# Reworked tail of the experts phase: final norms split over ACT, Pool and DVE, with new row shares for the first and last pairs

A Trainium2 kernel in raw Bass, reviewed for correctness before it was run.

## The reference

~~~python
import math
import jax, jax.numpy as jnp
from jax import lax
import numpy as np
D_MODEL = 1024
BATCH = 1
SEQ = 1024
DEPTH = 1
CHUNK = 64
POOL_WIDTH = 512
POOL_WINDOWS = (2, 4, 8, 16)
POOL_GROUPS = len(POOL_WINDOWS)
POOL_GROUP_DIM = POOL_WIDTH // POOL_GROUPS
HEAD_DIM = 64
N_Q_HEADS = 8
N_KV_HEADS = 2
GQA_GROUP = N_Q_HEADS // N_KV_HEADS
WINDOW = 128
WINDOW_CHUNKS = WINDOW // CHUNK
ROPE_THETA = 500000.0
ROT_DIM = HEAD_DIM // 4
Q_WIDTH = N_Q_HEADS * HEAD_DIM
KV_WIDTH = N_KV_HEADS * HEAD_DIM
IN_WIDTH = POOL_WIDTH + Q_WIDTH + 2 * KV_WIDTH + 2 * D_MODEL
SPLITS = (POOL_WIDTH,
          POOL_WIDTH + Q_WIDTH,
          POOL_WIDTH + Q_WIDTH + KV_WIDTH,
          POOL_WIDTH + Q_WIDTH + 2 * KV_WIDTH,
          POOL_WIDTH + Q_WIDTH + 2 * KV_WIDTH + D_MODEL)
PEER_HEADS = 8
PEER_QDIM = 256
PEER_HALF = PEER_QDIM // 2
N_KEYS = 128
N_EXPERTS = N_KEYS * N_KEYS
PEER_TOPK = 16
PEER_BLOCK = 128
EPS = 1e-6
kernel_name = "chunk_causal_pool_swa_peer_hybrid"
def rms_norm(x, g):
    xf = x.astype(jnp.float32)
    r = lax.rsqrt(jnp.mean(xf * xf, axis=-1, keepdims=True) + EPS)
    return (xf * r * g.astype(jnp.float32)).astype(x.dtype)
def rope_tables(seq):
    pos = jnp.arange(seq, dtype=jnp.float32)
    inv = ROPE_THETA ** (-jnp.arange(0, ROT_DIM, 2, dtype=jnp.float32) / ROT_DIM)
    ang = pos[:, None] * inv[None, :]
    return jnp.cos(ang)[:, None, :], jnp.sin(ang)[:, None, :]
def apply_partial_rope(t, cos, sin):
    tf = t.astype(jnp.float32)
    half = ROT_DIM // 2
    r1, r2, rest = tf[..., :half], tf[..., half:ROT_DIM], tf[..., ROT_DIM:]
    out = jnp.concatenate([r1 * cos - r2 * sin, r2 * cos + r1 * sin, rest], axis=-1)
    return out.astype(t.dtype)
def pool_mixer(p, w_grp, scale):
    B, S, _ = p.shape
    pf = p.astype(jnp.float32)
    cs = jnp.concatenate([jnp.zeros((B, 1, POOL_WIDTH), jnp.float32),
                          jnp.cumsum(pf, axis=1)], axis=1)
    t = jnp.arange(S)
    outs = []
    for g, w in enumerate(POOL_WINDOWS):
        sl = slice(g * POOL_GROUP_DIM, (g + 1) * POOL_GROUP_DIM)
        c = cs[..., sl]
        lo = jnp.maximum(t + 1 - w, 0)
        cnt = (t + 1 - lo).astype(jnp.float32)[None, :, None]
        mean = (c[:, t + 1] - c[:, lo]) / cnt
        pooled = (mean - pf[..., sl]).astype(p.dtype)
        outs.append(jnp.einsum('bsc,cd->bsd', pooled, w_grp[g]))
    return jnp.concatenate(outs, axis=-1) * scale
def window_attention(q, k, v, sinks):
    B, S = q.shape[:2]
    n_c = S // CHUNK
    qc = q.reshape(B, n_c, CHUNK, N_KV_HEADS, GQA_GROUP, HEAD_DIM)
    kc = k.reshape(B, n_c, CHUNK, N_KV_HEADS, HEAD_DIM)
    vc = v.reshape(B, n_c, CHUNK, N_KV_HEADS, HEAD_DIM)
    pad = ((0, 0), (1, 0), (0, 0), (0, 0), (0, 0))
    kb = jnp.concatenate([jnp.pad(kc[:, :-1], pad), kc], axis=2)
    vb = jnp.concatenate([jnp.pad(vc[:, :-1], pad), vc], axis=2)
    scores = jnp.einsum('bcqhgd,bckhd->bchgqk', qc, kb).astype(jnp.float32)
    scores = scores * (1.0 / math.sqrt(HEAD_DIM))
    key_slot = jnp.arange(WINDOW_CHUNKS * CHUNK)
    valid = (key_slot[None, :] >= CHUNK) | (jnp.arange(n_c)[:, None] > 0)
    scores = jnp.where(valid[None, :, None, None, None, :], scores, -1e30)
    sink = sinks.astype(jnp.float32).reshape(N_KV_HEADS, GQA_GROUP)
    sink = jnp.broadcast_to(sink[None, None, :, :, None, None], scores.shape[:-1] + (1,))
    probs = jax.nn.softmax(jnp.concatenate([scores, sink], axis=-1), axis=-1)[..., :-1]
    out = jnp.einsum('bchgqk,bckhd->bcqhgd', probs.astype(v.dtype), vb)
    return out.reshape(B, S, Q_WIDTH)
def peer_layer(h, w_q, keys_1, keys_2, expert_down, expert_up):
    B, S, D = h.shape
    T = B * S
    ht = h.reshape(T, D)
    q = (ht @ w_q).reshape(T, PEER_HEADS, PEER_QDIM)
    s1 = jnp.einsum('thd,kd->thk', q[..., :PEER_HALF], keys_1).astype(jnp.float32)
    s2 = jnp.einsum('thd,kd->thk', q[..., PEER_HALF:], keys_2).astype(jnp.float32)
    v1, i1 = lax.top_k(s1, PEER_TOPK)
    v2, i2 = lax.top_k(s2, PEER_TOPK)
    cand = (v1[..., :, None] + v2[..., None, :]).reshape(T, PEER_HEADS, PEER_TOPK * PEER_TOPK)
    vals, ci = lax.top_k(cand, PEER_TOPK)
    e_idx = (jnp.take_along_axis(i1, ci // PEER_TOPK, axis=-1) * N_KEYS
             + jnp.take_along_axis(i2, ci % PEER_TOPK, axis=-1))
    gates = jax.nn.softmax(vals, axis=-1)
    n_blk = T // PEER_BLOCK
    def block(args):
        hb, eb, gb = args
        u = jnp.take(expert_down, eb, axis=0)
        act = jax.nn.gelu(jnp.einsum('td,thkd->thk', hb, u).astype(jnp.float32))
        wv = (gb * act).astype(expert_up.dtype)
        vv = jnp.take(expert_up, eb, axis=0)
        return jnp.einsum('thk,thkd->td', wv, vv)
    y = lax.map(block, (ht.reshape(n_blk, PEER_BLOCK, D),
                        e_idx.reshape(n_blk, PEER_BLOCK, PEER_HEADS, PEER_TOPK),
                        gates.reshape(n_blk, PEER_BLOCK, PEER_HEADS, PEER_TOPK)))
    return y.reshape(B, S, D).astype(h.dtype)
def setup_inputs(seed: int = 0) -> dict:
    key = jax.random.key(seed)
    ks = jax.random.split(key, 17)
    f32 = jnp.float32
    n = lambda k, shape: jax.random.normal(k, shape, f32)
    return {
        "x": n(ks[0], (BATCH, SEQ, D_MODEL)),
        "g_mix": 1.0 + 0.02 * n(ks[1], (DEPTH, D_MODEL)),
        "w_in": n(ks[2], (DEPTH, D_MODEL, IN_WIDTH)) * D_MODEL ** -0.5,
        "w_pool_grp": n(ks[3], (DEPTH, POOL_GROUPS, POOL_GROUP_DIM, POOL_GROUP_DIM)) * POOL_GROUP_DIM ** -0.5,
        "pool_scale": 1.0 + 0.02 * n(ks[4], (DEPTH, POOL_WIDTH)),
        "attn_sinks": 0.5 * n(ks[5], (DEPTH, N_Q_HEADS)),
        "w_branch_pool": n(ks[6], (DEPTH, POOL_WIDTH, D_MODEL)) * POOL_WIDTH ** -0.5,
        "w_branch_attn": n(ks[7], (DEPTH, Q_WIDTH, D_MODEL)) * Q_WIDTH ** -0.5,
        "w_out": n(ks[8], (DEPTH, D_MODEL, D_MODEL)) * D_MODEL ** -0.5,
        "g_ffn": 1.0 + 0.02 * n(ks[9], (DEPTH, D_MODEL)),
        "w_peer_q": n(ks[10], (DEPTH, D_MODEL, PEER_HEADS * PEER_QDIM)) * D_MODEL ** -0.5,
        "peer_keys_1": n(ks[11], (DEPTH, N_KEYS, PEER_HALF)) * PEER_HALF ** -0.5,
        "peer_keys_2": n(ks[12], (DEPTH, N_KEYS, PEER_HALF)) * PEER_HALF ** -0.5,
        "expert_down": n(ks[13], (DEPTH, N_EXPERTS, D_MODEL)) * D_MODEL ** -0.5,
        "expert_up": n(ks[14], (DEPTH, N_EXPERTS, D_MODEL)) * PEER_HEADS ** -0.5,
        "g_final": 1.0 + 0.02 * n(ks[15], (D_MODEL,)),
    }
def reference(x, g_mix, w_in, w_pool_grp, pool_scale, attn_sinks, w_branch_pool,
              w_branch_attn, w_out, g_ffn, w_peer_q, peer_keys_1, peer_keys_2,
              expert_down, expert_up, g_final):
    B, S, _ = x.shape
    cos, sin = rope_tables(S)
    for l in range(DEPTH):
        h = rms_norm(x, g_mix[l])
        z = h @ w_in[l]
        p, q, k, v, gate_pool, gate_attn = jnp.split(z, SPLITS, axis=-1)
        q = apply_partial_rope(q.reshape(B, S, N_Q_HEADS, HEAD_DIM), cos, sin)
        k = apply_partial_rope(k.reshape(B, S, N_KV_HEADS, HEAD_DIM), cos, sin)
        v = v.reshape(B, S, N_KV_HEADS, HEAD_DIM)
        y_pool = pool_mixer(p, w_pool_grp[l], pool_scale[l]) @ w_branch_pool[l]
        y_attn = window_attention(q, k, v, attn_sinks[l]) @ w_branch_attn[l]
        merged = jax.nn.sigmoid(gate_pool) * y_pool + jax.nn.sigmoid(gate_attn) * y_attn
        x = x + merged @ w_out[l]
        x = x + peer_layer(rms_norm(x, g_ffn[l]), w_peer_q[l], peer_keys_1[l],
                           peer_keys_2[l], expert_down[l], expert_up[l])
    return rms_norm(x, g_final)
_drawn_inputs = setup_inputs
def setup_inputs(seed=0):
    import zlib
    import numpy as np
    out = dict(_drawn_inputs(seed))
    spreads = {}
    factors = {'g_mix': 2.83, 'pool_scale': 9.47, 'attn_sinks': 64.0, 'g_final': 23.536, 'g_ffn': 22.391}
    for name, (base, spread) in spreads.items():
        noise = np.random.default_rng([zlib.crc32(name.encode()), seed]).standard_normal(out[name].shape)
        drawn = base * np.exp(spread * noise) if base else spread * noise
        out[name] = __import__('jax').numpy.asarray(drawn.astype(out[name].dtype))
    for name, factor in factors.items():
        out[name] = (out[name] * factor).astype(out[name].dtype)
    return out
~~~

## The kernel before

This version passed the check below.

Parts that the change does not touch are left out, as marked.

~~~python
from contextlib import ExitStack
import concourse.bass as bass
from concourse import mybir
import numpy as np
P = 128
D = 1024
KD = D // P
T = 1024
TG = 512
NG = T // TG
TT = TG // P
NBLK = T // P
POOL_W = 512
NPOOL = 4
PAD = 16
NH = 8
HD = 64
CH = 64
WK = CH + P
PH = 8
NK = 128
NPAIR = NK // 2
TOPK = 16
NSEL = PH * TOPK
EPS = 1e-6
DB = 3
ND = NBLK - DB
DT = ND * P
LEAD = (TT - DB) * P
DENSE = [*range(TT, NBLK), *range(DB, TT)]
SPLIT = ((0, 2), (2, ND))
HALF_ROW = TOPK // 2
NCAND = TOPK + (HALF_ROW - 1) * HALF_ROW + HALF_ROW
NEG_BIG = -3.4028234e38
NBANK = 8
RING = 3
# ... lines 37 to 40 left out
ALU = mybir.AluOpType
ACT = mybir.ActivationFunctionType
AX = mybir.AxisListType
TILES = ([("p", j) for j in range(NPOOL)] + [("k",), ("v",)] + [("q", j) for j in range(4)]
# ... lines 45 to 47 left out
NTILE = len(TILES)
TILE = {tile: i for i, tile in enumerate(TILES)}
C_IDENT = 0
C_PERM = C_IDENT + P
C_IOTA = C_PERM + P
NCONST = C_IOTA + P
NMASK = P + 4 * WK
V_GMIX, V_GFFN, V_PSCALE = 0, KD, 2 * KD
V_SINK = V_PSCALE + NPOOL
NVEC = V_SINK + NH
R_COS, R_SIN, R_CNT = 0, TG, 2 * TG
NROPE = R_CNT + NPOOL * PAD
PRE = list(range(4, NPAIR, 10))
NPRE = 2 * len(PRE)
LAST = NG * NTILE + NPRE
EARLY = [("gp", 0), ("ga", 0), ("gp", 1), ("ga", 1)]
EARLY_BEHIND = {0: EARLY[2], 2: EARLY[3]}
LATE = {0: 4, 2: 5, 4: 6, 6: 7}
FIRST_LATE = min(LATE.values())
# ... lines 67 to 93 left out
JOBS = mixer_jobs()
NORMS = [(g, n) for g in range(NG) for n in range(2)]
ROOTS = {norm: ((0,), (1,), (2,), (3,)) for norm in NORMS}
ROOTS[0, 0] = ((0, 1), (2, 3))
ROOTS[1, 0] = ((0, 1, 2, 3),)
SCALES = {norm: ("dve", "dve", "act", "both") for norm in NORMS}
# ... lines 100 to 107 left out
SPLIT_OUT = KD - RING
NJ = len(JOBS)
NJ += -NJ % NBANK
def mixer(nc, io, scr):
    with ExitStack() as ctx:
# ... lines 113 to 124 left out
        def sem(name):
            return ctx.enter_context(nc.semaphore(name))
        banks = [ctx.enter_context(nc.psum_tensor(f"bank{i}", [P, 512], F32)) for i in range(NBANK)]
# ... lines 128 to 576 left out
        def _(act):
# ... lines 578 to 631 left out
            for g in range(NG):
# ... lines 633 to 635 left out
                for j in range(NPOOL):
                    wait_job(act, g, "p", j)
                    if g and j == 0:
                        act.wait_ge(carried, 3 * g)
                    nc.scalar.activation(pT[:, j, PAD:], bank("p", j)[:], ACT.Copy).then_inc(p_ready, 1)
                    after("p", j)
                keep_raw(g, 0, "k")
                after("k")
                wait_job(act, g, "v")
                nc.scalar.activation(q4[:, 3], bank("v")[:], ACT.Copy).then_inc(vT_kept, 1)
                after("v")
                for j in range(4):
                    keep_raw(g, 1 + j, "q", j)
                    after("q", j)
                    if j == 0:
                        wait_job(act, g, "vT")
                        nc.scalar.activation(v[:, 1:1 + TT].rearrange("p t c -> p (t c)"), bank("vT")[:],
                                             ACT.Copy).then_inc(v_ready, 1)
                def expon(t):
                    act.wait_ge(m_ready, g * TT + t + 1)
# ... lines 656 to 663 left out
                    for hd in range(NH):
                        src = bank("sc", t, hd // 2)[:, hd % 2 * WK:(hd % 2 + 1) * WK]
                        nc.scalar.activation(pr_of(t, hd // 4)[:, hd % 4, CH:], src, ACT.Exp, bias=negm[:, hd:hd + 1], scale=HD ** -0.5,
                                             accum_out=rs[t % 2][:, hd:hd + 1]).then_inc(exp_ready, 1)
                def keep_early(t):
                    wait_job(act, g, *EARLY[t])
                    nc.scalar.activation(sg[:, t // 2, t % 2], bank(*EARLY[t])[:], ACT.Copy).then_inc(early_kept, 1)
                    after(*EARLY[t])
                keep_early(0)
# ... lines 673 to 675 left out
                for t in range(TT):
                    wait_job(act, g, "grp", t)
                    nc.scalar.activation(ypT[:, t], bank("grp", t)[:], ACT.Copy,
                                         scale=vecs[:, V_PSCALE + t:V_PSCALE + t + 1]).then_inc(yp_ready, 1)
                    wait_job(act, g, "pv", t)
                    nc.scalar.activation(yaT[:, :, t * P:(t + 1) * P],
                                         bank("pv", t)[:].rearrange("p (j c) -> p j c", j=4), ACT.Copy).then_inc(yaT_ready, 1)
                    if t + 2 < TT:
                        expon(t + 2)
                    if t in EARLY_BEHIND:
                        keep_early(EARLY.index(EARLY_BEHIND[t]))
                def merge_high(m):
                    act.wait_ge(merged, g * KD + m + 1)
                    if m == KD // 2:
                        act.wait_ge(pooled_ready, (g + 1) * NPOOL)
                        if g + 1 < NG:
                            act.wait_ge(carried, 3 * g + 3)
                    nc.scalar.activation(mhi(m), sg[:, m % 2, 0], ACT.Copy).then_inc(m_high, 1)
                for m in range(KD):
                    for i, n in enumerate(("gp", "ga")):
# ... lines 696 to 713 left out
                for t in range(TT):
                    act.wait_ge(x2_ready, g * 2 * TT + 2 * t + 2)
                    squares(t, h[:, t]).then_inc(ssq_ready, 1)
                    root(g, 1, (t,))
                    if t == 2:
# ... lines 719 to 724 left out
                def keep_q(n):
                    wait_job(act, g, "pq", n)
                    if n >= 4:
                        wait_job(act, g, "ss", n - 4)
                    nc.scalar.activation(qd[:, n % 4], bank("pq", n)[:], ACT.Copy).then_inc(qd_ready, 1)
                    after("pq", n)
                more = g + 1 < NG
                keep_q(0)
                for n in range(2 * PH):
# ... lines 734 to 738 left out
                    nc.scalar.activation(s12[n // 4][:, n // 2 % 2, n % 2].rearrange("p t c -> p (t c)"), bank("ss", n)[:],
                                         ACT.Copy).then_inc(ss_ready, 1)
                    if more and n == 7:
                        for t in range(TT):
                            act.wait_ge(x_in[t], 16 * (g + 2))
                            ins = squares(t, junk[t][:])
                        ins.then_inc(ssq_ready, 1)
                    if more and n == 11:
                        root(g + 1, 0, range(TT))
                    if more and n >= 12:
                        scaled(g + 1, 0, n - 12)
                    if not more and n == 7:
                        act.wait_ge(lead_in, 64)
                        nc.scalar.activation(hT[:, :, TT], x[:, 0].rearrange("p (k n) -> p k n", k=KD),
                                             ACT.Copy).then_inc(lead_high, 1)
                if more:
                    turned(g + 1, 0)
# ... lines 756 to 765 left out
            for n in range(0, 3 * DT, 512):
                act.wait_ge(sel_turned, n // 512 + 1)
                size = min(512, 3 * DT - n)
                nc.scalar.activation(flat[:, n:n + size], banks[n // 512][:, 0:size], ACT.Copy).then_inc(sel_kept, 1)
        @block.gpsimd
        def _(pool):
# ... lines 772 to 783 left out
            def pool_mean(g, j):
# ... lines 785 to 793 left out
                link(nc.gpsimd.tensor_scalar(src[:, PAD:], src[:, PAD:], 1.0 / (2 << j), None, ALU.mult))
                nc.gpsimd.tensor_tensor(pooled[:, j], src[:, PAD:], pT[:, j, PAD:], ALU.subtract).then_inc(pooled_ready, 1)
                pool.wait_ge(pooled_ready, g * NPOOL + j + 1)
            def choose(g, hd, i):
# ... lines 798 to 817 left out
                link(nc.gpsimd.tensor_tensor(scaled, scaled, sel[:, 1, :, cols], ALU.add))
                nc.gpsimd.tensor_copy(eidx[:, :, cols], scaled).then_inc(chosen, 1)
                pool.wait_ge(chosen, g * PH + hd + 1)
            def keep_choice(g):
# ... lines 822 to 829 left out
            nc.gpsimd.memset(kT[:, 0:CH], 0.0)
            nc.gpsimd.memset(v[:, 0], 0.0).then_inc(zeroed, 1)
            pool.wait_ge(rinv_ready, roots_until(0, 0, 1))
            nc.gpsimd.tensor_scalar(h[:, 1], x[:, 1], rinv[:, 1:2], None, ALU.mult).then_inc(h_by["pool"], 1)
            for g in range(NG):
                first = g * NTILE
# ... lines 836 to 851 left out
                for m in range(KD):
# ... lines 853 to 860 left out
                    if m == 1 and g + 1 < NG:
                        wait_job(pool, g, "pv", TT - 1)
                        nc.gpsimd.tensor_copy(carry[:], pT[:, :, TG:TG + PAD]).then_inc(carried, 1)
                        nc.gpsimd.tensor_copy(kT[:, 0:CH], kT[:, TG:TG + CH]).then_inc(carried, 1)
                        nc.gpsimd.tensor_copy(v[:, 0], v[:, TT]).then_inc(carried, 1)
                if g:
                    through("out", 4)
# ... lines 868 to 883 left out
                else:
# ... lines 885 to 889 left out
                    pool.wait_ge(h32_out, 16)
                    nc.gpsimd.memset(pr[:, :, 0:CH], 0.0).then_inc(zeroed, 1)
        @block.vector
        def _(dve):
# ... lines 894 to 901 left out
            def linked():
                dve.wait_ge(dve_own, own[0])
            def norm_start(g, n, of):
                dve.wait_ge(ssq_ready, roots_until(g, n, of[0]))
                at = slice(of[0], of[-1] + 1)
                nc.vector.tensor_scalar(var[:, at], ssq[:, at], 1.0 / D, EPS, ALU.mult, ALU.add).then_inc(var_ready, 1)
            def norm_end(g, n, of):
                dve.wait_ge(std_ready, roots_until(g, n, of[0]))
                at = slice(of[0], of[-1] + 1)
                link(nc.vector.reciprocal(rinv[:, at], std[:, at]))
                link(nc.vector.tensor_tensor(tmp[:, at], rinv[:, at], rinv[:, at], ALU.mult))
                link(nc.vector.tensor_tensor(tmp[:, at], tmp[:, at], var[:, at], ALU.mult))
                link(nc.vector.tensor_scalar(tmp[:, at], tmp[:, at], -0.5, 1.5, ALU.mult, ALU.add))
                nc.vector.tensor_tensor(rinv[:, at], rinv[:, at], tmp[:, at], ALU.mult).then_inc(rinv_ready, 1)
            def scaled(g, n, t):
                dve.wait_ge(rinv_ready, roots_until(g, n, t))
                ds = part_scaled("dve", g, n, t)
                nc.vector.tensor_scalar(h[:, t, ds], x[:, t, ds], rinv[:, t:t + 1], None, ALU.mult).then_inc(h_by["dve"], 1)
            def turned_low(g, n, k):
                job = ("xT2" if n else "xT", k)
# ... lines 922 to 983 left out
            def last_choice():
# ... lines 985 to 989 left out
                nc.vector.tensor_tensor(sel[:, 1, :, (PH - 1) * TOPK:].unsqueeze(3), hit[:, :, :, 0:1], hit[:, :, :, 1:2],
                                        ALU.add).then_inc(last_chosen, 1)
            def gates_of(g):
                by_head = gate[:].rearrange("p t (h k) -> p t h k", h=PH)
# ... lines 994 to 1011 left out
            for g in range(NG):
# ... lines 1013 to 1018 left out
                for i in range(5):
# ... lines 1020 to 1023 left out
                    to = q4[:, i - 1] if i else kT[:, CH:]
                    nc.vector.tensor_tensor(to, rot[:, 0], rot[:, 1], ALU.add).then_inc(roped, 1)
                    dve.wait_ge(roped, g * 5 + i + 1)
                sink = vecs[:, V_SINK:V_SINK + NH]
# ... lines 1028 to 1072 left out
                for m in range(KD):
# ... lines 1074 to 1077 left out
                    linked()
                    nc.vector.tensor_tensor(sg[:, m % 2, 0], sg[:, m % 2, 0], sg[:, m % 2, 1], ALU.add).then_inc(merged, 1)
                    dve.wait_ge(m_high, g * KD + m + 1)
                    nc.vector.tensor_tensor(mlo[:, m], sg[:, m % 2, 0], mhi(m).bitcast(F32), ALU.subtract).then_inc(m_low, 1)
# ... lines 1082 to 1095 left out
                for t in range(TT):
                    if t:
                        finish_norm(t - 1)
                    for n in range(2):
                        wait_job(dve, g, "xo", t, n)
                        part = x[:, t, n * 512:(n + 1) * 512]
                        nc.vector.tensor_tensor(part, part, bank("xo", t, n)[:], ALU.add).then_inc(x2_ready, 1)
                    norm_start(g, 1, (t,))
                finish_norm(TT - 1)
# ... lines 1105 to 1117 left out
                for hd in range(PH):
                    if more and hd == 2:
                        norm_start(g + 1, 0, range(TT))
                    if more and hd == 3:
                        dve.wait_ge(h2_ready, DB)
                        norm_end(g + 1, 0, range(TT))
                    if more and hd == FIRST_LATE:
# ... lines 1125 to 1134 left out
TC = 64
NTC = DT // TC
QUADS = TC // 4
SOON = 8
SPLIT_AHEAD = 16
def gate_table(nc, io, scr, kept, late):
    ROH = 4
    NQUAD = NTC * QUADS
    const, cols = kept["const"], kept["cols"]
    chunk_out, first_out = late["chunk_out"], late["first_out"]
    with ExitStack() as ctx:
        def sem(name):
            return ctx.enter_context(nc.semaphore(name))
# ... lines 1148 to 1150 left out
        banks = [ctx.enter_context(nc.psum_tensor(f"tbank{i}", [P, 512], F32)) for i in range(ROH)]
        iota = ctx.enter_context(nc.psum_tensor("tiota", [P, P], F32))[:]
# ... lines 1153 to 1178 left out
        def _(act):
            nc.scalar.activation(iota, const[:, C_IOTA:C_IOTA + P], ACT.Copy).then_inc(iota_ready, 1)
            for u in range(NQUAD):
                c, t = u // QUADS, u % QUADS * 4
                if t == 0 and c >= 2:
                    act.wait_ge(chunk_out[c % 2], 16 * (c // 2))
                if u + SPLIT_AHEAD == NQUAD:
                    act.wait_ge(late["tdown_in"][0], 16)
                    nc.scalar.activation(late["tdown_hi"][:, 0], late["tdown"][:, 0], ACT.Copy).then_inc(late["down_high"], 1)
                act.wait_ge(quad_done, u + 1)
                nc.scalar.activation(out[:, c % 2].rearrange("p q e t -> p t (q e)")[:, t:t + 4],
                                     banks[u % ROH][:].rearrange("p (t i) -> p t i", t=4), ACT.Copy).then_inc(quad_kept, 1)
        @block.vector
        def _(dve):
# ... lines 1193 to 1200 left out
        def _(pool):
            for u in range(NQUAD):
                pool.wait_ge(hot_ready, u + 1)
                of = cols[:, 2, 4 * u:4 * u + 4]
                nc.gpsimd.tensor_tensor(hot[:, u % ROH, 0], hot[:, u % ROH, 0], of.unsqueeze(2).to_broadcast([P, 4, P]),
                                        ALU.mult).then_inc(hot_weighed, 1)
            pool.wait_ge(late["down_high"], 1)
            nc.gpsimd.tensor_tensor(late["tdown_lo"][:, 0], late["tdown"][:, 0], late["tdown_hi"][:, 0].bitcast(F32),
                                    ALU.subtract).then_inc(late["down_low"], 1)
RU = 8
ROWS = [(kind, b, k) for b in range(DB) for kind in ("dot", "up")
        for k in range(NSEL)]
NROW = len(ROWS)
def row_at(kind, b, k):
    return ROWS.index((kind, b, k))
SHARE = [3 if p + 1 in PRE else 10 for p in range(NPAIR)]
def rows_of_pair(p):
    a, b = (sum(SHARE[:n]) * NROW // sum(SHARE) for n in (p, p + 1))
    return range(a, b)
def parts(rows, shares):
    cut = [len(rows) * sum(shares[:i]) // sum(shares) for i in range(len(shares) + 1)]
    return [rows[a:b] for a, b in zip(cut, cut[1:])]
def places_of_experts(nc, io, scr, kept, ctx):
    taken = [kept["end_h"]]
    def sb(name, shape, dt=F32):
        at = taken[0]
        size = 4
        for n in shape[1:]:
            size *= n
        taken[0] += (size + 31) // 32 * 32
        assert taken[0] <= nc.sbuf_usable_end, taken[0] - nc.sbuf_usable_end
        return nc.alloc_sbuf_tensor_at(name, shape, dt, offset=at)
    def sem(name):
        return ctx.enter_context(nc.semaphore(name))
    late = {}
    late["w"] = sb("w", [P, 2, DT])
    late["act"], late["stat"] = sb("e_act", [P, DB, NSEL]), sb("e_stat", [P, 5, ND])
    by_parity = ("gates", [P, NTC, 2, TC], F32), ("w_hi", [P, 2, DT], F32R), ("w_lo", [P, 2, DT], F32R), (
        "tup_hi", [P, 2, D], F32R), ("tup_lo", [P, 2, D], F32R)
    for name, shape, dt in by_parity:
        late[name] = [sb(f"{name}0", shape, dt)]
    late["split_at"] = taken[0]
    late["tdown_hi"], late["tdown_lo"] = sb("tdown_hi", [P, 2, D], F32R), sb("tdown_lo", [P, 2, D], F32R)
    late["down_high"], late["down_low"] = sem("down_high"), sem("down_low")
    late["out_at"] = taken[0]
    late["up"] = sb("up", [P, RU, D])
# ... lines 1247 to 1258 left out
    def first_loads(sp):
        for q in range(2):
            sp.dma_start(late["tdown"][:, q], io["downT"][q]).then_inc(late["tdown_in"][q], 16)
        for q in range(2):
            sp.dma_start(late["tup"][:, q], io["up"][q * P:(q + 1) * P]).then_inc(late["tup_in"][q], 16)
        sp.dma_start(late["idx"][:], scr["eidx"][0:DB].rearrange("t p n -> p t n")).then_inc(late["idx_in"], 16)
        sp.dma_start(late["gate"][:], scr["gate"][0:DB].rearrange("t p n -> p t n")).then_inc(late["gate_in"], 16)
        for t, b in enumerate(DENSE):
            sp.dma_start(late["y"][:, t], scr["x2"][b]).then_inc(late["y_in"], 16)
        sp.dma_start(late["h2"][:], scr["h2"][0]).then_inc(late["h2_in"], 16)
        sp.dma_start(late["x2"][:], scr["x2"][0]).then_inc(late["x2_in"], 16)
    late["first_loads"] = first_loads
    return late
def normal(p):
    return p - sum(n < p for n in PRE)
def experts(nc, io, scr, kept, late):
# ... lines 1275 to 1281 left out
    with ExitStack() as ctx:
        def sem(name):
            return ctx.enter_context(nc.semaphore(name))
        abank = ctx.enter_context(nc.psum_tensor("abank", [P, 2, 512], F32))
        ybank = [ctx.enter_context(nc.psum_tensor(f"ybank{i}", [P, 512], F32)) for i in range(4)]
        acc = ctx.enter_context(nc.psum_tensor("acc", [P, D], F32))
        h2_row = acc
        up_in = [sem(f"up_in{i}") for i in range(RU)]
        row_used = sem("row_used")
        h2_kept = sem("e_h2_kept")
        dots_act = sem("e_dots_act")
        wts_ready = sem("wts_ready")
        acc_read = sem("acc_read")
        ssq_ready = sem("e_ssq_ready")
        norm_own = sem("norm_own")
        var_ready, std_ready = sem("e_var_ready"), sem("e_std_ready")
        normed = sem("normed")
        out_done, y_out = sem("out_done"), sem("y_out")
        pre_in = [sem(f"e_pre_in{i}") for i in range(2)]
        down_high, down_low = late["down_high"], late["down_low"]
        up_high, up_low = sem("up_high"), sem("up_low")
        gates_in = [sem(f"gates_in{i}") for i in range(2)]
        a_ready = sem("a_ready")
        gl_ready = sem("gl_ready")
        w_ready, w_high, w_low = sem("w_ready"), sem("w_high"), sem("w_low")
        y_ready = sem("y_ready")
# ... lines 1308 to 1310 left out
        def _(sp):
            def load_tdown(p, q):
                if p in PRE:
                    return
                sp.wait_ge(down_low, 2 * (normal(p) - 1) + q + 1)
                sp.dma_start(tdown[:, q], io["downT"][2 * p + q]).then_inc(tdown_in[q], 16)
            def load_pre(p, q):
                sp.wait_ge(w_low, 2 * (p - 1) + q + 1)
                sp.dma_start(w[:, q], scr["pre"][2 * PRE.index(p) + q]).then_inc(pre_in[q], 16)
            def load_tup(p, q):
                sp.wait_ge(up_low, 2 * (p - 1) + q + 1)
# ... lines 1322 to 1339 left out
            load_gates(2)
            sp.dma_start(gfin[:], io["gfin"]).then_inc(gfin_in, 16)
            for p in range(NPAIR):
                if p + 2 < NPAIR:
# ... lines 1344 to 1346 left out
                    load_tdown(p + 3, 0)
                if p + 2 < NPAIR:
                    load_tup(p + 2, 1)
                if p + 3 < NPAIR:
                    load_gates(p + 3)
                if p + 2 in PRE:
                    for q in range(2):
                        load_pre(p + 2, q)
                for b in range(DB):
                    if row_at("up", b, NSEL - 1) in rows_of_pair(p):
                        sp.wait_ge(normed, b + 1)
                        sp.dma_start(io["out"][b], x2[:]).then_inc(out_done, 16)
                        if b + 1 < DB:
                            sp.wait_ge(out_done, 16 * (b + 1))
                            sp.dma_start(x2[:], scr["x2"][b + 1]).then_inc(x2_in, 16)
                    if b > 0 and row_at("dot", b - 1, NSEL - 8) in rows_of_pair(p):
                        sp.wait_ge(h2_kept, b)
                        sp.dma_start(h2[:], scr["h2"][b]).then_inc(h2_in, 16)
            for t in range(ND):
                sp.wait_ge(normed, DB + t + 1)
                sp.dma_start(io["out"][DENSE[t]], y[:, t]).then_inc(y_out, 16)
            sp.wait_ge(out_done, 16 * DB)
            sp.wait_ge(y_out, 16 * ND)
        @block.gpsimd
        def _(pool):
            def gather(n):
                kind, b, k = ROWS[n]
                if n >= RU:
                    pool.wait_ge(row_used, n - RU + 1)
                nc.gpsimd.indirect_dma_start(up[:, n % RU], None, io["up" if kind == "up" else "down"],
                                             bass.IndirectOffsetOnAxis(idx[:, b, k:k + 1], 0)).then_inc(up_in[n % RU], 16)
            def down_rest(p, q):
                if p in PRE:
                    return
                pool.wait_ge(down_high, 2 * normal(p) + q + 1)
                nc.gpsimd.tensor_tensor(tdown_lo[:, q], tdown[:, q], tdown_hi[:, q].bitcast(F32), ALU.subtract).then_inc(down_low, 1)
            def up_rest(p, q):
                pool.wait_ge(up_high, 2 * p + q + 1)
                nc.gpsimd.tensor_tensor(tup_lo[p % 2][:, q], tup[:, q], tup_hi[p % 2][:, q].bitcast(F32),
                                        ALU.subtract).then_inc(up_low, 1)
            down_rest(0, 1)
            for q in range(2):
                up_rest(0, q)
            pool.wait_ge(idx_in, 16)
            pool.wait_ge(chunk_out[0], 16 * (NTC // 2))
            down_rest(1, 0)
            for p in range(NPAIR):
                a, b, c, d = parts(rows_of_pair(p), (2, 3, 2, 3))
                for n in a:
                    gather(n)
                if p + 1 < NPAIR:
                    down_rest(p + 1, 1)
                for n in b:
                    gather(n)
                if p + 1 < NPAIR:
                    up_rest(p + 1, 0)
                for n in c:
                    gather(n)
                if p + 2 < NPAIR:
                    down_rest(p + 2, 0)
                for n in d:
                    gather(n)
                if p + 1 < NPAIR:
                    up_rest(p + 1, 1)
        @block.tensor
        def _(pe):
            def down_half(p, q, half):
                if p in PRE:
                    return
                if half == 0:
                    pe.wait_ge(down_low, 2 * normal(p) + q + 1)
                    if q:
                        pe.wait_ge(gl_ready, 2 * p + 1)
                    elif p:
                        pe.wait_ge(gl_ready, 2 * (p - 2 if p - 1 in PRE else p - 1) + 2)
                a, b = SPLIT[half]
                out = abank[:, half, 0:(b - a) * P].rearrange("p (t c) -> p t c", c=P)
# ... lines 1424 to 1453 left out
        def _(act):
            def down_high_of(p, q):
                if p in PRE:
                    return
                act.wait_ge(tdown_in[q], 16 * (normal(p) + 1))
                if p:
                    act.wait_ge(a_ready, 2 * (normal(p) - 1) + q + 1)
                nc.scalar.activation(tdown_hi[:, q], tdown[:, q], ACT.Copy).then_inc(down_high, 1)
            def up_high_of(p, q):
                act.wait_ge(tup_in[q], 16 * (p + 1))
                if p >= 2:
                    act.wait_ge(y_ready, 2 * ND * (p - 1))
                if p == 1:
                    act.wait_ge(chunk_out[1], 16 * (NTC // 2))
                nc.scalar.activation(tup_hi[p % 2][:, q], tup[:, q], ACT.Copy).then_inc(up_high, 1)
            def expert_gelu(p, q):
                if p in PRE:
                    act.wait_ge(pre_in[q], 16 * (PRE.index(p) + 1))
                    nc.scalar.activation(w[:, q], w[:, q], ACT.Gelu_apprx_tanh).then_inc(gl_ready, 1)
                    return
                act.wait_ge(a_ready, 2 * normal(p) + q + 1)
                if p:
                    act.wait_ge(w_low, 2 * (p - 1) + q + 1)
# ... lines 1477 to 1479 left out
            def weights_high(p, q):
                act.wait_ge(w_ready, 2 * p + q + 1)
                if p >= 2:
                    act.wait_ge(y_ready, 2 * ND * (p - 1))
                nc.scalar.activation(w_hi[p % 2][:, q], w[:, q], ACT.Copy).then_inc(w_high, 1)
            def keep_h2(b):
                act.wait_ge(h2_in, 16 * (b + 1))
                if b:
                    act.wait_ge(acc_read, b)
                nc.scalar.activation(h2_row[:], h2[:], ACT.Copy).then_inc(h2_kept, 1)
            def root(c, n):
                act.wait_ge(var_ready, c + 1)
                nc.scalar.activation(stat[:, 2, 0:n], stat[:, 1, 0:n], ACT.Sqrt).then_inc(std_ready, 1)
            def row_events(rows):
                for n in rows:
                    kind, b, k = ROWS[n]
                    if kind == "dot" and k == NSEL - 1:
                        act.wait_ge(row_used, n + 1)
                        nc.scalar.activation(act_of[:, b], act_of[:, b], ACT.Gelu_apprx_tanh).then_inc(dots_act, 1)
                    if kind == "up" and k == NSEL - 1:
                        if b + 1 < DB:
                            keep_h2(b + 1)
                        root(b, 1)
            down_high_of(0, 1)
            for q in range(2):
                up_high_of(0, q)
            for q in range(2):
                expert_gelu(0, q)
                down_high_of(1, q)
            for q in range(2):
                weights_high(0, q)
            keep_h2(0)
            for p in range(NPAIR):
                a, b = parts(rows_of_pair(p), (5, 5))
                if p + 1 < NPAIR:
                    up_high_of(p + 1, 0)
                row_events(a)
                if p + 1 < NPAIR:
                    expert_gelu(p + 1, 0)
                if p + 2 < NPAIR:
                    down_high_of(p + 2, 0)
                if p + 1 < NPAIR:
                    up_high_of(p + 1, 1)
                    weights_high(p + 1, 0)
                row_events(b)
                if p + 1 < NPAIR:
                    expert_gelu(p + 1, 1)
                if p + 2 < NPAIR:
                    down_high_of(p + 2, 1)
                if p + 1 < NPAIR:
                    weights_high(p + 1, 1)
            act.wait_ge(normed, DB)
            for t in range(ND):
                act.wait_ge(y_added, 2 * (ND * (NPAIR - 1) + t + 1))
                if t == 0:
                    act.wait_ge(row_used, NROW)
                nc.scalar.activation(up[:, t], y[:, t], ACT.Square, accum_out=stat[:, 0, t:t + 1]).then_inc(ssq_ready, 1)
            root(DB, ND)
        @block.vector
        def _(dve):
            link_count = [0]
            def link(ins):
                link_count[0] += 1
                ins.then_inc(norm_own, 1)
                dve.wait_ge(norm_own, link_count[0])
            def row(n):
                kind, b, k = ROWS[n]
                dve.wait_ge(up_in[n % RU], 16 * (n // RU + 1))
                src = up[:, n % RU]
                if kind == "dot":
                    if k == 0:
                        dve.wait_ge(h2_kept, b + 1)
                    nc.vector.tensor_tensor_reduce(out=src, in0=src, in1=h2_row[:], scale=1.0, scalar=0.0, op0=ALU.mult,
                                                   op1=ALU.add, accum_out=act_of[:, b, k:k + 1]).then_inc(row_used, 1)
                    return
                if k == 0:
# ... lines 1556 to 1558 left out
                    nc.vector.tensor_tensor(act_of[:, b], act_of[:, b], gate_of[:, b], ALU.mult).then_inc(wts_ready, 1)
                    dve.wait_ge(wts_ready, b + 1)
                    nc.vector.tensor_scalar(acc[:], src, act_of[:, b, 0:1], None, ALU.mult).then_inc(row_used, 1)
                else:
                    dve.wait_ge(row_used, n)
                    nc.vector.scalar_tensor_tensor(out=acc[:], in0=src, scalar=act_of[:, b, k:k + 1], in1=acc[:],
                                                   op0=ALU.mult, op1=ALU.add).then_inc(row_used, 1)
                if k == NSEL - 1:
                    finish_block(n, b)
            def finish(c, rows):
                ssq, var, std, rinv, tmp = (stat[:, i, 0:len(rows)] for i in range(5))
                nc.vector.tensor_scalar(var, ssq, 1.0 / D, EPS, ALU.mult, ALU.add).then_inc(var_ready, 1)
                dve.wait_ge(std_ready, c + 1)
                link(nc.vector.reciprocal(rinv, std))
                link(nc.vector.tensor_tensor(tmp, rinv, rinv, ALU.mult))
                link(nc.vector.tensor_tensor(tmp, tmp, var, ALU.mult))
                link(nc.vector.tensor_scalar(tmp, tmp, -0.5, 1.5, ALU.mult, ALU.add))
                link(nc.vector.tensor_tensor(rinv, rinv, tmp, ALU.mult))
                for i, at in enumerate(rows):
                    nc.vector.scalar_tensor_tensor(out=at, in0=at, scalar=rinv[:, i:i + 1], in1=gfin[:],
                                                   op0=ALU.mult, op1=ALU.mult).then_inc(normed, 1)
            def finish_block(n, b):
                dve.wait_ge(row_used, n + 1)
                dve.wait_ge(x2_in, 16 * (b + 1))
                link(nc.vector.tensor_tensor(x2[:], x2[:], acc[:], ALU.add))
                nc.vector.tensor_tensor_reduce(out=acc[:], in0=x2[:], in1=x2[:], scale=1.0, scalar=0.0, op0=ALU.mult,
                                               op1=ALU.add, accum_out=stat[:, 0, 0:1]).then_inc(acc_read, 1)
                dve.wait_ge(acc_read, b + 1)
                if b == 0:
                    dve.wait_ge(gfin_in, 16)
                finish(b, [x2[:]])
            def weights(p, q):
                if q == 0:
                    dve.wait_ge(gates_in[p % 2], 16 * (p // 2 + 1))
                dve.wait_ge(gl_ready, 2 * p + q + 1)
                by = w[:, q].rearrange("p (c t) -> p c t", t=TC)
                nc.vector.tensor_tensor(by, by, gates[p % 2][:, :, q], ALU.mult).then_inc(w_ready, 1)
            def weights_rest(p, q):
                dve.wait_ge(w_high, 2 * p + q + 1)
                nc.vector.tensor_tensor(w_lo[p % 2][:, q], w[:, q], w_hi[p % 2][:, q].bitcast(F32), ALU.subtract).then_inc(w_low, 1)
            def add_y(p, t):
                n = ND * p + t
                for i in range(2):
                    dve.wait_ge(y_ready, 2 * n + i + 1)
                    part = y[:, t, i * 512:(i + 1) * 512]
                    nc.vector.tensor_tensor(part, part, ybank[n % 2 * 2 + i][:], ALU.add).then_inc(y_added, 1)
            for q in range(2):
                weights(0, q)
            for q in range(2):
                weights_rest(0, q)
            dve.wait_ge(y_in, 16 * ND)
            for p in range(NPAIR):
                more = p + 1 < NPAIR
                a, b, c, d, e = parts(rows_of_pair(p), (3, 2, 1, 3, 1))
                if p:
                    add_y(p - 1, ND - 1)
                for n in a:
                    row(n)
                add_y(p, 0)
                for n in b:
                    row(n)
                if more:
                    weights(p + 1, 0)
                for n in c:
                    row(n)
                add_y(p, 1)
# ... lines 1625 to 1627 left out
                    row(n)
                add_y(p, 2)
                for n in e:
                    row(n)
                if more:
                    weights(p + 1, 1)
                add_y(p, 3)
                if more:
                    weights_rest(p + 1, 1)
            add_y(NPAIR - 1, ND - 1)
            dve.wait_ge(ssq_ready, ND)
            finish(DB, [y[:, t] for t in range(ND)])
def build(nc, io):
    scr = {n: nc.dram_tensor(f"all_{n}", shape, dt, kind="Internal").ap() for n, shape, dt in (
        ("x2", (NBLK, P, D), F32), ("h2", (DB, P, D), F32), ("h2T", (P, KD * LEAD), F32), ("pre", (NPRE, P, DT), F32),
        ("eidx", (NBLK, P, NSEL), I32), ("sel1", (NBLK, P, NSEL), F32), ("sel2", (NBLK, P, NSEL), F32),
        ("gate", (NBLK, P, NSEL), F32), ("table", (NPAIR, P, NTC, 2 * TC), F32))}
    kept = mixer(nc, io, scr)
    with ExitStack() as ctx:
        late = places_of_experts(nc, io, scr, kept, ctx)
        gate_table(nc, io, scr, kept, late)
# ... lines 1649 to 1660 left out
def constants():
# ... lines 1662 to 1680 left out
    for base in (0, HD):
        table[0, base:base + rot] = np.tile(np.cos(ang).T, (2, 1))
        table[1, base:base + rot] = np.tile(np.sin(ang).T, (2, 1))
# ... lines 1684 to 1704 left out
def kernel(**inputs):
# ... lines 1706 to 1709 left out
    io = {n: nc.dram_tensor(f"in_{n}", a.shape, F32, kind="ExternalInput").ap() for n, a in arrays.items()}
    io["out"] = nc.dram_tensor("out", (NBLK, P, D), F32, kind="ExternalOutput").ap()
# ... lines 1712 to 1715 left out
~~~

## The change

The change shortens the end of the kernel by overlapping the final RMS norm of the five dense blocks with the last gathered rows. Blocks 0–2 get their squares and root while DVE is still on the last rows, and blocks 3–4 follow. ACT scales four blocks by their reciprocal root, Pool multiplies those by `gfin`, and DVE finishes the fifth. The gathered block's statistics move to a sixth column of `stat`, and the row shares are rebalanced by giving pair 0 fewer rows.

~~~diff
--- before.py
+++ after.py
@@ -1207,14 +1207,16 @@
             pool.wait_ge(late["down_high"], 1)
             nc.gpsimd.tensor_tensor(late["tdown_lo"][:, 0], late["tdown"][:, 0], late["tdown_hi"][:, 0].bitcast(F32),
                                     ALU.subtract).then_inc(late["down_low"], 1)
 RU = 8
+LAST_ROOTS = ((0, 1, 2), (3, 4))
+BY_POOL = 4
 ROWS = [(kind, b, k) for b in range(DB) for kind in ("dot", "up")
         for k in range(NSEL)]
 NROW = len(ROWS)
 def row_at(kind, b, k):
     return ROWS.index((kind, b, k))
-SHARE = [3 if p + 1 in PRE else 10 for p in range(NPAIR)]
+SHARE = [3 if p + 1 in PRE else 10 if p else 6 for p in range(NPAIR)]
 def rows_of_pair(p):
     a, b = (sum(SHARE[:n]) * NROW // sum(SHARE) for n in (p, p + 1))
     return range(a, b)
 def parts(rows, shares):
@@ -1233,9 +1235,9 @@
     def sem(name):
         return ctx.enter_context(nc.semaphore(name))
     late = {}
     late["w"] = sb("w", [P, 2, DT])
-    late["act"], late["stat"] = sb("e_act", [P, DB, NSEL]), sb("e_stat", [P, 5, ND])
+    late["act"], late["stat"] = sb("e_act", [P, DB, NSEL]), sb("e_stat", [P, 5, ND + 1])
     by_parity = ("gates", [P, NTC, 2, TC], F32), ("w_hi", [P, 2, DT], F32R), ("w_lo", [P, 2, DT], F32R), (
         "tup_hi", [P, 2, D], F32R), ("tup_lo", [P, 2, D], F32R)
     for name, shape, dt in by_parity:
         late[name] = [sb(f"{name}0", shape, dt)]
@@ -1294,9 +1296,10 @@
         acc_read = sem("acc_read")
         ssq_ready = sem("e_ssq_ready")
         norm_own = sem("norm_own")
         var_ready, std_ready = sem("e_var_ready"), sem("e_std_ready")
-        normed = sem("normed")
+        normed, normed_pool = sem("normed"), sem("normed_pool")
+        rinv_ready, block_rinv, y_scaled = sem("e_rinv_ready"), sem("e_block_rinv"), sem("e_y_scaled")
         out_done, y_out = sem("out_done"), sem("y_out")
         pre_in = [sem(f"e_pre_in{i}") for i in range(2)]
         down_high, down_low = late["down_high"], late["down_low"]
         up_high, up_low = sem("up_high"), sem("up_low")
@@ -1352,9 +1355,9 @@
                 if p + 2 in PRE:
                     for q in range(2):
                         load_pre(p + 2, q)
                 for b in range(DB):
-                    if row_at("up", b, NSEL - 1) in rows_of_pair(p):
+                    if row_at("up", b, NSEL - 1) in rows_of_pair(p) and p + 1 < NPAIR:
                         sp.wait_ge(normed, b + 1)
                         sp.dma_start(io["out"][b], x2[:]).then_inc(out_done, 16)
                         if b + 1 < DB:
                             sp.wait_ge(out_done, 16 * (b + 1))
@@ -1362,9 +1365,15 @@
                     if b > 0 and row_at("dot", b - 1, NSEL - 8) in rows_of_pair(p):
                         sp.wait_ge(h2_kept, b)
                         sp.dma_start(h2[:], scr["h2"][b]).then_inc(h2_in, 16)
             for t in range(ND):
-                sp.wait_ge(normed, DB + t + 1)
+                if t == len(LAST_ROOTS[0]):
+                    sp.wait_ge(normed, DB)
+                    sp.dma_start(io["out"][DB - 1], x2[:]).then_inc(out_done, 16)
+                if t < BY_POOL:
+                    sp.wait_ge(normed_pool, t + 1)
+                else:
+                    sp.wait_ge(normed, DB + t - BY_POOL + 1)
                 sp.dma_start(io["out"][DENSE[t]], y[:, t]).then_inc(y_out, 16)
             sp.wait_ge(out_done, 16 * DB)
             sp.wait_ge(y_out, 16 * ND)
         @block.gpsimd
@@ -1390,9 +1399,9 @@
             pool.wait_ge(idx_in, 16)
             pool.wait_ge(chunk_out[0], 16 * (NTC // 2))
             down_rest(1, 0)
             for p in range(NPAIR):
-                a, b, c, d = parts(rows_of_pair(p), (2, 3, 2, 3))
+                a, b, c, d = parts(rows_of_pair(p), (2, 3, 3, 2))
                 for n in a:
                     gather(n)
                 if p + 1 < NPAIR:
                     down_rest(p + 1, 1)
@@ -1407,8 +1416,13 @@
                 for n in d:
                     gather(n)
                 if p + 1 < NPAIR:
                     up_rest(p + 1, 1)
+            for t in range(BY_POOL):
+                pool.wait_ge(y_scaled, t + 1)
+                if t == 0:
+                    pool.wait_ge(gfin_in, 16)
+                nc.gpsimd.tensor_tensor(y[:, t], y[:, t], gfin[:], ALU.mult).then_inc(normed_pool, 1)
         @block.tensor
         def _(pe):
             def down_half(p, q, half):
                 if p in PRE:
@@ -1486,11 +1500,11 @@
                 act.wait_ge(h2_in, 16 * (b + 1))
                 if b:
                     act.wait_ge(acc_read, b)
                 nc.scalar.activation(h2_row[:], h2[:], ACT.Copy).then_inc(h2_kept, 1)
-            def root(c, n):
+            def root(c, at):
                 act.wait_ge(var_ready, c + 1)
-                nc.scalar.activation(stat[:, 2, 0:n], stat[:, 1, 0:n], ACT.Sqrt).then_inc(std_ready, 1)
+                nc.scalar.activation(stat[:, 2, at], stat[:, 1, at], ACT.Sqrt).then_inc(std_ready, 1)
             def row_events(rows):
                 for n in rows:
                     kind, b, k = ROWS[n]
                     if kind == "dot" and k == NSEL - 1:
@@ -1498,9 +1512,9 @@
                         nc.scalar.activation(act_of[:, b], act_of[:, b], ACT.Gelu_apprx_tanh).then_inc(dots_act, 1)
                     if kind == "up" and k == NSEL - 1:
                         if b + 1 < DB:
                             keep_h2(b + 1)
-                        root(b, 1)
+                        root(b, slice(ND, ND + 1))
             down_high_of(0, 1)
             for q in range(2):
                 up_high_of(0, q)
             for q in range(2):
@@ -1512,8 +1526,10 @@
             for p in range(NPAIR):
                 a, b = parts(rows_of_pair(p), (5, 5))
                 if p + 1 < NPAIR:
                     up_high_of(p + 1, 0)
+                if p + 1 == NPAIR:
+                    break
                 row_events(a)
                 if p + 1 < NPAIR:
                     expert_gelu(p + 1, 0)
                 if p + 2 < NPAIR:
@@ -1527,15 +1543,25 @@
                 if p + 2 < NPAIR:
                     down_high_of(p + 2, 1)
                 if p + 1 < NPAIR:
                     weights_high(p + 1, 1)
-            act.wait_ge(normed, DB)
-            for t in range(ND):
+            def squares(t):
                 act.wait_ge(y_added, 2 * (ND * (NPAIR - 1) + t + 1))
-                if t == 0:
-                    act.wait_ge(row_used, NROW)
-                nc.scalar.activation(up[:, t], y[:, t], ACT.Square, accum_out=stat[:, 0, t:t + 1]).then_inc(ssq_ready, 1)
-            root(DB, ND)
+                nc.scalar.activation(tdown[:, 0], y[:, t], ACT.Square, accum_out=stat[:, 0, t:t + 1]).then_inc(ssq_ready, 1)
+            def scaled(t):
+                act.wait_ge(rinv_ready, 1 if t in LAST_ROOTS[0] else 2)
+                nc.scalar.activation(y[:, t], y[:, t], ACT.Copy, scale=stat[:, 3, t:t + 1]).then_inc(y_scaled, 1)
+            act.wait_ge(down_low, 2 * normal(NPAIR))
+            for t in LAST_ROOTS[0]:
+                squares(t)
+            root(DB - 1, slice(0, len(LAST_ROOTS[0])))
+            squares(3)
+            for t in LAST_ROOTS[0]:
+                scaled(t)
+            squares(4)
+            root(DB, slice(ND, ND + 1))
+            root(DB + 1, slice(3, 5))
+            scaled(3)
         @block.vector
         def _(dve):
             link_count = [0]
             def link(ins):
@@ -1564,30 +1590,36 @@
                     nc.vector.scalar_tensor_tensor(out=acc[:], in0=src, scalar=act_of[:, b, k:k + 1], in1=acc[:],
                                                    op0=ALU.mult, op1=ALU.add).then_inc(row_used, 1)
                 if k == NSEL - 1:
                     finish_block(n, b)
-            def finish(c, rows):
-                ssq, var, std, rinv, tmp = (stat[:, i, 0:len(rows)] for i in range(5))
-                nc.vector.tensor_scalar(var, ssq, 1.0 / D, EPS, ALU.mult, ALU.add).then_inc(var_ready, 1)
+            def norm_start(at):
+                nc.vector.tensor_scalar(stat[:, 1, at], stat[:, 0, at], 1.0 / D, EPS, ALU.mult, ALU.add).then_inc(var_ready, 1)
+            def norm_root(c, at):
+                var, std, rinv, tmp = (stat[:, i, at] for i in range(1, 5))
                 dve.wait_ge(std_ready, c + 1)
                 link(nc.vector.reciprocal(rinv, std))
                 link(nc.vector.tensor_tensor(tmp, rinv, rinv, ALU.mult))
                 link(nc.vector.tensor_tensor(tmp, tmp, var, ALU.mult))
                 link(nc.vector.tensor_scalar(tmp, tmp, -0.5, 1.5, ALU.mult, ALU.add))
-                link(nc.vector.tensor_tensor(rinv, rinv, tmp, ALU.mult))
-                for i, at in enumerate(rows):
-                    nc.vector.scalar_tensor_tensor(out=at, in0=at, scalar=rinv[:, i:i + 1], in1=gfin[:],
-                                                   op0=ALU.mult, op1=ALU.mult).then_inc(normed, 1)
+                nc.vector.tensor_tensor(rinv, rinv, tmp, ALU.mult).then_inc(rinv_of[at.start], 1)
+            def norm_apply(at, t):
+                nc.vector.scalar_tensor_tensor(out=at, in0=at, scalar=stat[:, 3, t:t + 1], in1=gfin[:],
+                                               op0=ALU.mult, op1=ALU.mult).then_inc(normed, 1)
+            rinv_of = {ND: block_rinv, 0: rinv_ready, 3: rinv_ready}
             def finish_block(n, b):
                 dve.wait_ge(row_used, n + 1)
                 dve.wait_ge(x2_in, 16 * (b + 1))
                 link(nc.vector.tensor_tensor(x2[:], x2[:], acc[:], ALU.add))
                 nc.vector.tensor_tensor_reduce(out=acc[:], in0=x2[:], in1=x2[:], scale=1.0, scalar=0.0, op0=ALU.mult,
-                                               op1=ALU.add, accum_out=stat[:, 0, 0:1]).then_inc(acc_read, 1)
+                                               op1=ALU.add, accum_out=stat[:, 0, ND:ND + 1]).then_inc(acc_read, 1)
                 dve.wait_ge(acc_read, b + 1)
                 if b == 0:
                     dve.wait_ge(gfin_in, 16)
-                finish(b, [x2[:]])
+                at = slice(ND, ND + 1)
+                norm_start(at)
+                norm_root(b + (b + 1 == DB), at)
+                dve.wait_ge(block_rinv, b + 1)
+                norm_apply(x2[:], ND)
             def weights(p, q):
                 if q == 0:
                     dve.wait_ge(gates_in[p % 2], 16 * (p // 2 + 1))
                 dve.wait_ge(gl_ready, 2 * p + q + 1)
@@ -1608,11 +1640,13 @@
                 weights_rest(0, q)
             dve.wait_ge(y_in, 16 * ND)
             for p in range(NPAIR):
                 more = p + 1 < NPAIR
-                a, b, c, d, e = parts(rows_of_pair(p), (3, 2, 1, 3, 1))
                 if p:
                     add_y(p - 1, ND - 1)
+                if not more:
+                    break
+                a, b, c, d, e = parts(rows_of_pair(p), (3, 2, 1, 3, 1))
                 for n in a:
                     row(n)
                 add_y(p, 0)
                 for n in b:
@@ -1633,11 +1667,27 @@
                     weights(p + 1, 1)
                 add_y(p, 3)
                 if more:
                     weights_rest(p + 1, 1)
-            add_y(NPAIR - 1, ND - 1)
+            p = NPAIR - 1
+            *ahead, e, f = parts(rows_of_pair(p), (3, 3, 2, 4, 2, 2))
+            for t, rows in enumerate(ahead):
+                for n in rows:
+                    row(n)
+                add_y(p, t)
+            dve.wait_ge(ssq_ready, 3)
+            norm_start(slice(0, 3))
+            for n in e:
+                row(n)
+            norm_root(DB - 1, slice(0, 3))
+            add_y(p, ND - 1)
+            for n in f:
+                row(n)
             dve.wait_ge(ssq_ready, ND)
-            finish(DB, [y[:, t] for t in range(ND)])
+            norm_start(slice(3, 5))
+            norm_root(DB + 1, slice(3, 5))
+            dve.wait_ge(rinv_ready, 2)
+            norm_apply(y[:, ND - 1], ND - 1)
 def build(nc, io):
     scr = {n: nc.dram_tensor(f"all_{n}", shape, dt, kind="Internal").ap() for n, shape, dt in (
         ("x2", (NBLK, P, D), F32), ("h2", (DB, P, D), F32), ("h2T", (P, KD * LEAD), F32), ("pre", (NPRE, P, DT), F32),
         ("eidx", (NBLK, P, NSEL), I32), ("sel1", (NBLK, P, NSEL), F32), ("sel2", (NBLK, P, NSEL), F32),
~~~

## The check

The check is the build for the chip, then a run in the instruction-level simulator with its race detector on. The run must end, and the outputs must be finite and agree with the reference within bounds. The ways it can end:

A. it passes
B. a data race: two accesses to the same memory (SBUF, PSUM or DRAM) that nothing orders, a PSUM bank conflict among them
C. a semaphore race: a wait that different increments can meet, or an increment or clear that is not ordered with a wait and can change what the wait sees
D. deadlock or hang: instructions wait on each other for ever, whether the build finds the cycle, the simulator stops, or the run times out
E. NaN or inf turns up in an output or on the way
F. wrong values: finite, but they differ from the reference by more than the check allows
G. a read of memory that was never written or still holds another tile's data, or an access out of bounds
H. the build refuses the kernel: no space, an operand or instruction that the hardware rules do not allow, or a check of the builder such as low-precision accumulation
I. the chip stops the program with an error

## The review, before the run

**Row split.** `SHARE` now sums to 594. Pair 0 gets 7 rows and pair 63 gets rows 755..767, which is 13. `parts(..., (3, 3, 2, 4, 2, 2))` cuts these at 2, 4, 6, 9, 11, 13, so `ahead` has exactly four lists and `add_y(p, 0..3)` are all issued. `add_y(62, 4)` still runs before the `break`, and row 767 falls in `f`. ACT's early `break` skips only the event of row 767, whose root is now explicit.

**Moved block ends.**
- Row 127 is index 12 of pair 10, row 255 is index 7 of pair 21, and row 511 is index 10 of pair 42.
- In each case ACT has already issued `expert_gelu(p + 1, 0)`, `down_high_of(p + 2, 0)` and `weights_high(p + 1, 0)` when it blocks in `row_events(b)`. DVE and Pool can therefore reach the row.
- Pool's new (2, 3, 3, 2) split makes `down_rest(p + 2, 0)` wait for row index 1 of the pair, which depends on nothing later. No cycle was found; PE's loop is not shown.

**Semaphore counts.**
- `var_ready` runs 1, 2 (blocks 0, 1), 3 (columns 0:3), 4 (block 2), 5 (columns 3:5). `root(2)`, `root(3)`, `root(4)` and `norm_root(2)`, `norm_root(b + 1 = 3)`, `norm_root(4)` use the same order.
- `ssq_ready` reaches 3 and then 5. `rinv_ready` reaches 1 and then 2. `y_scaled` and `normed_pool` reach 4, and `normed` reaches 4.
- SP waits for `normed` 3 before storing `x2`, and for `DB + 4 - 4 + 1 = 4` before `y[:, 4]`. `out_done` ends at 48 and `y_out` at 80.
- `normal(64)` is 58, so `down_low` 116 is reachable and is the last value.

**Buffers with a closed order.**
- `y[:, t]`: `add_y` to squares by `y_added`; squares to `scaled` through `ssq_ready` and `rinv_ready`; then Pool by `y_scaled`; then the store by `normed_pool`. `y[:, 4]` is ordered by `ssq_ready` 5.
- `gfin` is guarded by `gfin_in` on Pool and on DVE.
- `stat` keeps its padded size: 120 bytes against 100, both rounded to 128. Column 5 no longer meets columns 0..4.
- Within `norm_root` every dependent step is linked, and the last one is awaited through `block_rinv` or `rinv_ready`.
- `tdown[:, 0]` against Pool and the loads: `act.wait_ge(down_low, 2 * normal(NPAIR))` closes it. The wait also covers ACT's own earlier read, since Pool waited for `down_high`.

**The place that deserves the least trust.** The squares now discard their elementwise output into one place: `nc.scalar.activation(tdown[:, 0], y[:, t], ACT.Square, ...)`. The old code used `up[:, t]`, five different rows.

`squares(0)`, `squares(1)` and `squares(2)` write the same 4 KiB per partition. Between them ACT waits only for `y_added`, which DVE raises without waiting for any square: its first `ssq_ready` wait comes after all four `ahead` parts. So nothing makes square 1 wait for square 0 to complete, nor square 2 for square 1. `squares(3)` is separated from the first three by `root`, whose `var_ready` follows `ssq_ready` 3. `squares(4)` is not separated from `squares(3)`: `scaled` waits only for `rinv_ready` 1, and `y_added` does not depend on square 3.

The values are junk, so results cannot suffer. The race detector, however, judges accesses, not use. The surrounding code treats overlaps within one engine as needing a semaphore even for temporaries. DVE waits on `roped` right after consuming `rot`. Pool waits on `pooled_ready` before the next mean. The mixer gives the four squares separate `junk[t]` buffers. The Trainium skill's VectorE page states that program order and the drain do not make a same-engine dependency safe, though it measures read-after-write only. If the detector accepts ACT's in-order queue for two writes, this version passes.

**Numerics.** Scaling by `rinv` and then by `gfin` keeps the product to rounding. Pool touches SBUF only, and Copy with a pointer scale is already used in the mixer.

Chances: A 39, B 50, C 2, D 4, E 1, F 1, G 1, H 2, I 0.

Forecast: B

## The result

The version failed with a data race.

~~~text
RaceCondition: Single-core race (core 0)
WRITE(e_tdown_9709) without proper synchronization with prior op WRITE(e_tdown_9709) which is Activation instruction #1255, but this WRITE is only synchronized with Activation instructions through #1254.
Prior Instruction I-27947 : ACT Activation wait:S[y_added]>=632 out=[dt.float32@e_tdown_9709_set:[[2048, 128], [1, 1024]], dt.float32@e_stat_9690_set:[[30, 128], [1, 1]]] in=[dt.float32@e_y_9711_set:[[5120, 128], [1, 1024]], 0, 1, 0] func=ActivationFunctionType.Square  update:S[e_ssq_ready]++1
Current Instruction I-27949 : ACT Activation wait:S[y_added]>=634 out=[dt.float32@e_tdown_9709_set:[[2048, 128], [1, 1024]], dt.float32@e_stat_9690_set+1:[[30, 128], [1, 1]]] in=[dt.float32@e_y_9711_set+1024:[[5120, 128], [1, 1024]], 0, 1, 0] func=ActivationFunctionType.Square  update:S[e_ssq_ready]++1
~~~

## The repair

A later version passed the same check. Against the failing version:

~~~diff
--- before.py
+++ after.py
@@ -1540,23 +1540,26 @@
                 row_events(b)
                 if p + 1 < NPAIR:
                     expert_gelu(p + 1, 1)
                 if p + 2 < NPAIR:
                     down_high_of(p + 2, 1)
                 if p + 1 < NPAIR:
                     weights_high(p + 1, 1)
             def squares(t):
                 act.wait_ge(y_added, 2 * (ND * (NPAIR - 1) + t + 1))
-                nc.scalar.activation(tdown[:, 0], y[:, t], ACT.Square, accum_out=stat[:, 0, t:t + 1]).then_inc(ssq_ready, 1)
+                nc.scalar.activation(junk[t], y[:, t], ACT.Square, accum_out=stat[:, 0, t:t + 1]).then_inc(ssq_ready, 1)
             def scaled(t):
                 act.wait_ge(rinv_ready, 1 if t in LAST_ROOTS[0] else 2)
                 nc.scalar.activation(y[:, t], y[:, t], ACT.Copy, scale=stat[:, 3, t:t + 1]).then_inc(y_scaled, 1)
+            junk = [tdown[:, 0], tdown[:, 1], tup[:, 0], tup[:, 1], h2[:]]
             act.wait_ge(down_low, 2 * normal(NPAIR))
+            act.wait_ge(up_low, 2 * NPAIR)
+            act.wait_ge(h2_kept, DB)
             for t in LAST_ROOTS[0]:
                 squares(t)
             root(DB - 1, slice(0, len(LAST_ROOTS[0])))
             squares(3)
             for t in LAST_ROOTS[0]:
                 scaled(t)
             squares(4)
             root(DB, slice(ND, ND + 1))
             root(DB + 1, slice(3, 5))
~~~

## Which parts matter

Each of these was run through the same check:

- only the part of the repair at lines 1553 to 1554 (from `act.wait_ge(down_low, 2 * normal(NPAIR))`) of the failing version: failed with a data race, as before

## Why

**The fault.** The change gives every final square the same place for its discarded elementwise output: `nc.scalar.activation(tdown[:, 0], y[:, t], ACT.Square, accum_out=stat[:, 0, t:t + 1])`. The earlier version wrote `up[:, t]`, a different row for each `t`, so its squares never overlapped one another.

**Which two instructions.** `squares(t)` waits for `y_added` at `2 * (ND * (NPAIR - 1) + t + 1)`. With `ND` 5 and `NPAIR` 64, that is 2 * (315 + 1) = 632 for `t` = 0 and 634 for `t` = 1. These are the two waits in the message, so the prior write is `squares(0)` and the current one is `squares(1)`. Both outputs are `e_tdown_9709_set:[[2048, 128], [1, 1024]]`, the same 1024 elements in each partition. Their `stat` columns differ, as do the rows of `y` they read.

**Why nothing orders them.** The only wait between the two is `y_added` at 634. DVE raises it in `add_y(p, 0)` and `add_y(p, 1)` of the last pair. DVE's first wait on a square is `dve.wait_ge(ssq_ready, 3)`, which comes after all four lists of `ahead`. No increment that `squares(1)` waits for is therefore made to follow the completion of `squares(0)`. The detector does not count ACT's program order as ordering: the write is "only synchronized with Activation instructions through #1254", and the prior write is #1255.

By the same reading `squares(2)` is unordered with the first two, and `squares(4)` with `squares(3)`. `squares(3)` is ordered after the first three, because `root(DB - 1, ...)` waits for `var_ready` 3, which DVE raises after `ssq_ready` 3. The message names only the first pair, so these other pairs are read from the code.

**What repairs it.** The lines that matter are `junk = [tdown[:, 0], tdown[:, 1], tup[:, 0], tup[:, 1], h2[:]]` and the output `junk[t]`. Each square gets its own 4 KiB per partition, so no two squares write the same bytes. The overlap itself is gone, which is a cure and not a silencing.

The two added waits do not remove the race. Run without the changed output line, so with every square still writing `tdown[:, 0]`, they failed "with a data race, as before". They guard the new places:
- `act.wait_ge(up_low, 2 * NPAIR)` waits for Pool's last read of `tup`. Pool had waited for `up_high`, so ACT's own read is covered too.
- `act.wait_ge(h2_kept, DB)` waits for ACT's last `keep_h2`, which reads `h2`.
- `tdown[:, 1]` needed nothing new. The existing wait for `down_low` at 2 * 58 = 116 covers both halves.

**What stays open.** `junk` without the two waits was not run. The order may already exist through other chains. For `h2`, DVE waits for `h2_kept` 3 at the first dot row of block 2, long before it raises the `y_added` values that the squares wait for. For `tup` the chain would run through PE lines that are left out. Keeping one buffer and adding `act.wait_ge(ssq_ready, t)` before each square would also order the writes; that is not run, and it would make each square wait for the one before it.

## On a chip

Probably only the checker objects: no code shown reads `tdown[:, 0]` after these squares, so as far as the printed code goes the order in which two squares land there does not reach an output, and the sums go to separate `stat` columns. The Trainium skill's PSUM page also calls ScalarE's queue strict FIFO. This rests on the code and that page; no chip run is shown.

## The review in hindsight

The review was right in letter and place. The deciding step was to ask what `y_added` depends on: "DVE raises without waiting for any square: its first `ssq_ready` wait comes after all four `ahead` parts." That leaves no path from `squares(0)` to `squares(1)`, the very pair the tool reported. It also separated `squares(3)` correctly through `root` and named the unordered `squares(4)`.

Its main doubt was whether the detector would accept ACT's in-order queue for two writes, and it left 39 for a pass on that account. The code it cited leaned the other way: the mixer's `squares(t, junk[t][:])` uses one buffer per square, and the replaced line used `up[:, t]`. The other suspicions it closed (row counts, root order, store waits) were consistent with the repair, which touches none of them.

## What to carry to other kernels

When several instructions of one engine discard output into a scratch buffer, check write against write: here the race detector reported two writes to the same bytes from one engine, with no wait between them that depended on the first, although no code shown reads those bytes afterwards. A change that folds per-trip scratch of one engine (ACT, DVE or Pool) into one buffer needs, between each pair of writers, a wait that depends on the first having completed, or an explicit drain of that engine; a wait on another engine's progress counts only if that progress depends on the first writer's completion. Giving each writer its own place removes the overlap between them, and each new place must then be checked against its own earlier users, while added waits that do not cover the pair leave the race as it was.
